# A change to a kernel

A Trainium2 kernel in Tile. Each change is traced through the code before it is run; then its result is given, and at the end why.

## The inputs

From the reference program:

~~~python
D_MODEL = 2048
BATCH = 1
SEQ = 256
DEPTH = 1
N_META = 16
ATTN_HEADS = 8
ATTN_HEAD_DIM = 128
D_ATTN = ATTN_HEADS * ATTN_HEAD_DIM
D_SSM = D_MODEL // 2
SSM_GROUP = 16
SSM_GROUPS = D_SSM // SSM_GROUP
SSM_STATE = 64
D_FF = 5632
CONV_WIDTH = 3
Q_BLOCK = 128
EPS = 1e-6
IN_SPLITS = [D_ATTN, D_ATTN, D_ATTN, ATTN_HEADS, D_SSM, D_MODEL, D_MODEL]
N_IN = sum(IN_SPLITS)
IN_OFFSETS = [int(o) for o in np.cumsum(IN_SPLITS)[:-1]]
kernel_name = "hybrid_s5_forgetting_attn_convffn"
_drawn_inputs = setup_inputs
def setup_inputs(seed: int = 0) -> dict:
    key = jax.random.key(seed)
    ks = jax.random.split(key, 24)
    nrm = lambda k, s, sc: jax.random.normal(k, s, jnp.float32) * sc
    Dp = DEPTH
    n_idx = jnp.arange(SSM_STATE, dtype=jnp.float32)
    return {
        "x": nrm(ks[0], (BATCH, SEQ, D_MODEL), 1.0),
        "meta": nrm(ks[1], (N_META, D_MODEL), 1.0),
        "g_mix": 1.0 + nrm(ks[2], (Dp, D_MODEL), 0.01),
        "w_in": nrm(ks[3], (Dp, D_MODEL, N_IN), D_MODEL ** -0.5),
        "b_f": jax.random.uniform(ks[4], (Dp, ATTN_HEADS), jnp.float32, 1.0, 6.0),
        "lam_re": -0.5 + nrm(ks[5], (Dp, SSM_GROUPS, SSM_STATE), 0.01),
        "lam_im": math.pi * n_idx + nrm(ks[6], (Dp, SSM_GROUPS, SSM_STATE), 0.01),
        "log_dt": jax.random.uniform(ks[7], (Dp, SSM_GROUPS), jnp.float32, math.log(1e-3), math.log(1e-1)),
        "b_re": nrm(ks[8], (Dp, SSM_GROUPS, SSM_STATE, SSM_GROUP), (2 * SSM_GROUP) ** -0.5),
        "b_im": nrm(ks[9], (Dp, SSM_GROUPS, SSM_STATE, SSM_GROUP), (2 * SSM_GROUP) ** -0.5),
        "c_re": nrm(ks[10], (Dp, SSM_GROUPS, SSM_GROUP, SSM_STATE), (2 * SSM_STATE) ** -0.5),
        "c_im": nrm(ks[11], (Dp, SSM_GROUPS, SSM_GROUP, SSM_STATE), (2 * SSM_STATE) ** -0.5),
        "d_skip": nrm(ks[12], (Dp, D_SSM), 1.0),
        "w_glu": nrm(ks[13], (Dp, D_SSM, 2 * D_MODEL), D_SSM ** -0.5),
        "w_attn_o": nrm(ks[14], (Dp, D_ATTN, D_MODEL), D_ATTN ** -0.5),
        "w_out": nrm(ks[15], (Dp, D_MODEL, D_MODEL), D_MODEL ** -0.5),
        "g_ffn": 1.0 + nrm(ks[16], (Dp, D_MODEL), 0.01),
        "w_up": nrm(ks[17], (Dp, D_MODEL, 2 * D_FF), D_MODEL ** -0.5),
        "conv_w": nrm(ks[18], (Dp, CONV_WIDTH, D_FF), CONV_WIDTH ** -0.5),
        "conv_b": nrm(ks[19], (Dp, D_FF), 0.01),
        "w_down": nrm(ks[20], (Dp, D_FF, D_MODEL), D_FF ** -0.5),
        "g_final": 1.0 + nrm(ks[21], (D_MODEL,), 0.01),
    }
def setup_inputs(seed=0):
    import zlib
    import numpy as np
    out = dict(_drawn_inputs(seed))
    spreads = {}
    factors = {'g_mix': 8.0,
     'lam_re': 64.0,
     'lam_im': 38.68,
     'log_dt': 38.832,
     'b_re': 54.008,
     'b_im': 53.864,
     'c_re': 54.44,
     'c_im': 54.864,
     'g_ffn': 32.797,
     'conv_b': 45.794,
     'g_final': 30.56}
    for name, (base, spread) in spreads.items():
        noise = np.random.default_rng([zlib.crc32(name.encode()), seed]).standard_normal(out[name].shape)
        drawn = base * np.exp(spread * noise) if base else spread * noise
        out[name] = __import__('jax').numpy.asarray(drawn.astype(out[name].dtype))
    for name, factor in factors.items():
        out[name] = (out[name] * factor).astype(out[name].dtype)
    return out
~~~

## The kernel

This version passes the check below. Parts that the changes do not touch are left out, as marked.

~~~python
import math
from collections import deque
import numpy as np
import concourse.bass as bass
import concourse.tile as tile
from concourse import mybir
F32 = mybir.dt.float32
F32R = mybir.dt.float32r
I32 = mybir.dt.int32
AF = mybir.ActivationFunctionType
ALU = mybir.AluOpType
PSUM = bass.MemoryType.PSUM
DRAM = bass.MemoryType.DRAM
P = 128
D = 2048
KT = D // P
L = 272
T0 = 14
NT = L - T0
NO = 256
H = 8
QB = 86
QN = 3
S_T = 32
NJ = L // 2
J0 = T0 // 2
NY = NJ - J0
DFF = 5632
FT = DFF // P
EPS = 1e-6
UNIT = 1024
C_GMIX, C_GFFN, C_CW, C_CB, C_DSK, C_LR, C_LI, C_LDT, C_BF, N_PRM = 0, 16, 32, 164, 208, 216, 248, 280, 312, 313
K_ID, K_M16, K_GL, K_SEL, K_ONE, N_CST = 0, 128, 256, 258, 266, 394
U_B = 16
U_GB = U_B + 48
U_AO = U_GB + 32
U_GA = U_AO + 16
U_GLU = U_GA + 32
U_OUT = U_GLU + 32
U_UP = U_OUT + 32
U_DN = U_UP + 4 * FT
N_UNITS = U_DN + 2 * FT
def hybrid_block(tc, hT, wall, wf, prm, cst, bc, gfin, out):
    nc = tc.nc
    V, A, G, PE = nc.vector, nc.scalar, nc.gpsimd, nc.tensor
    pools = {}
    def open_pool(key, **kw):
        cm = tc.tile_pool(name=key, **kw)
        pools[key] = (cm, cm.__enter__())
        return pools[key][1]
    def close_pool(key):
        pools.pop(key)[0].__exit__(None, None, None)
    sched = tc.manual_schedule()
    sched.__enter__()
    const = open_pool("const", bufs=1)
    dram = open_pool("dram", bufs=1, space=DRAM)
    wpool = open_pool("wpool", bufs=1)
    apool = open_pool("apool", bufs=1, side="right")
    LOAD_AHEAD, CAST_AHEAD = 6, 2
# ... lines 60 to 63 left out
    st = {}
    def dv(n=1):
        for _ in range(n):
            if dvq:
                popped[0] += 1
                dvq.popleft()()
    def load(i, parts=1):
        if i >= N_UNITS or i in raws:
            return
        raws[i] = wpool.tile([P, UNIT], F32, tag="raw", name=f"raw{i}", bufs=4)
        n = UNIT // parts
        for c in range(parts):
            nc.sync.dma_start(raws[i][:, c * n:(c + 1) * n], wall[i][:, c * n:(c + 1) * n])
    def cast(i, parts=1):
        if i >= N_UNITS:
            return
        w = raws.pop(i)
        hi = wpool.tile([P, UNIT], F32R, tag="hi", name=f"hi{i}", bufs=3)
        lo = wpool.tile([P, UNIT], F32R, tag="lo", name=f"lo{i}", bufs=3)
        if parts == 1:
            A.copy(hi, w)
        cuts = [0, 344, 688, UNIT] if dvq else [0, UNIT]
        if parts > 1:
            cuts = list(range(0, UNIT + 1, UNIT // parts))
        for a, b in zip(cuts, cuts[1:]):
            if parts > 1:
                A.copy(hi[:, a:b], w[:, a:b])
            V.tensor_sub(lo[:, a:b], w[:, a:b], hi[:, a:b].bitcast(F32))
            dv()
        his[i], los[i] = hi, lo
    csb = const.tile([P, N_CST], F32, name="csb")
    psb = const.tile([P, N_PRM], F32, name="psb")
    ident = csb[:, K_ID:K_ID + P]
    glm = csb[:, K_GL:K_GL + 2]
    ones = csb[:, K_ONE:K_ONE + P]
    hgH = apool.tile([P, KT, L], F32R, name="hgH")
    hgL = apool.tile([P, KT, L], F32R, name="hgL")
    rstd = const.tile([P, L], F32, name="rstd")
    ssq = const.tile([P, L], F32, name="ssq")
    def newton_rsqrt(dst, src, pool, n, tag, emit=lambda f: f()):
        p = dst.shape[0]
        x, nh, t = (pool.tile([p, n], F32, name=tag + c) for c in "xht")
        bi = pool.tile([p, n], I32, name=tag + "i")
        emit(lambda: V.tensor_scalar(x, src, 1.0 / D, EPS, ALU.mult, ALU.add))
        emit(lambda: V.tensor_single_scalar(bi, x.bitcast(I32), 1, ALU.logical_shift_right))
        emit(lambda: V.tensor_scalar(nh, x, -0.5, None, ALU.mult))
        emit(lambda: V.tensor_scalar(dst.bitcast(I32), bi, -1.0, 1597463007.0, ALU.mult, ALU.add))
        for _ in range(3):
            emit(lambda: V.tensor_mul(t, dst, dst))
            emit(lambda: V.tensor_mul(t, t, nh))
            emit(lambda: V.scalar_tensor_tensor(dst, t, 1.5, dst, ALU.add, ALU.mult))
    mix = open_pool("mix", bufs=1)
    agH = mix.tile([P, H, NT], F32R, name="agH")
    agL = mix.tile([P, H, NT], F32R, name="agL")
    gb = mix.tile([P, KT, NT], F32, name="gb")
    fq = mix.tile([QB, QN, H], F32, name="fq")
    nF_d = dram.tile([H, L], F32, name="nF_d")
    ssm = open_pool("ssm", bufs=1)
    u = ssm.tile([P, 8, 2, NJ], F32, name="u")
    acoef = ssm.tile([P, 4, S_T], F32, name="acoef")
    Bc = ssm.tile([P, 2, S_T, 2, 16], F32, name="Bc")
    Cc = ssm.tile([P, 2, S_T, 2, 16], F32, name="Cc")
    K0 = ssm.tile([P, 8, P], F32, name="K0")
# ... lines 127 to 129 left out
    h = pro.tile([P, KT, L], F32, name="h")
    wfs = pro.tile([P, KT, 32], F32, name="wfs")
    bcs = pro.tile([P, 4, S_T, 16], F32, name="bcs")
    cp = open_pool("coef", bufs=1, side="right")
    nc.scalar.dma_start(psb, prm)
    nc.sync.dma_start(h[:, 0:1, :], hT[:, 0:1, :])
    load(0, 4)
    nc.sync.dma_start(h[:, 1:2, :], hT[:, 1:2, :])
    load(1)
    nc.sync.dma_start(h[:, 2:5, :], hT[:, 2:5, :])
    load(2)
    nc.sync.dma_start(h[:, 5:10, :], hT[:, 5:10, :])
    load(3)
    nc.sync.dma_start(h[:, 10:16, :], hT[:, 10:16, :])
    def hg_prep(kt):
        if kt >= KT:
            return
        g = psb[:, C_GMIX + kt:C_GMIX + kt + 1]
        A.activation(hgH[:, kt, :], h[:, kt, :], AF.Copy, scale=g)
        V.scalar_tensor_tensor(hgL[:, kt, :], h[:, kt, :], g, hgH[:, kt, :].bitcast(F32),
                               ALU.mult, ALU.subtract)
        sq = pro.tile([P, L], F32, tag="sq", name=f"sq{kt}", bufs=2)
        A.activation(sq if kt else ssq, h[:, kt, :], AF.Square)
        if kt:
            V.tensor_add(ssq, ssq, sq)
    class Coef:
        def __init__(self, pool, p, n, tag):
            self.pool, self.p, self.n, self.tag, self.k, self.spare = pool, p, n, tag, 0, []
        def new(self):
            if self.spare:
                return self.spare.pop()
            self.k += 1
            return self.pool.tile([self.p, self.n], F32, name=f"{self.tag}{self.k}")
        def free(self, *ts):
            self.spare.extend(ts)
        def ts(self, x, s1, o1, s2=None, o2=None, dst=None):
            r = self.new() if dst is None else dst
            if s2 is None:
                dvq.append(lambda: V.tensor_scalar(r, x, s1, None, o1))
            else:
                dvq.append(lambda: V.tensor_scalar(r, x, s1, s2, o1, o2))
            return r
        def tt(self, x, y, op, dst=None):
            r = self.new() if dst is None else dst
            dvq.append(lambda: V.tensor_tensor(r, x, y, op))
            return r
        def stt(self, x, s, o1, y, o2, dst=None):
            r = self.new() if dst is None else dst
            dvq.append(lambda: V.scalar_tensor_tensor(r, x, s, y, o1, o2))
            return r
        def recip(self, x):
            dvq.append(lambda: V.reciprocal(x, x))
        def horner(self, x, cs):
            q = self.ts(x, cs[0], ALU.mult)
            for c in cs[1:]:
                self.stt(q, c, ALU.add, x, ALU.mult, dst=q)
            return q
        def exp_parts(self, x):
            magic = 12582912.0 + 127.0
            x = self.ts(x, -87.0, ALU.max, 88.0, ALU.min)
            t = self.ts(x, 1.4426950408889634, ALU.mult, magic, ALU.add)
            k = self.ts(t, -magic, ALU.add)
            r = self.stt(k, -0.693359375, ALU.mult, x, ALU.add, dst=x)
            self.stt(k, 2.12194440e-4, ALU.mult, r, ALU.add, dst=r)
            self.free(k)
            em1 = self.horner(r, [1.0 / math.factorial(n) for n in range(8, 0, -1)])
            self.free(r)
            dvq.append(lambda: V.tensor_single_scalar(t.bitcast(I32), t.bitcast(I32), 23, ALU.logical_shift_left))
            return t, em1
        def exp(self, x):
            pw, em1 = self.exp_parts(x)
            self.free(pw)
            return self.stt(em1, 1.0, ALU.add, pw, ALU.mult, dst=em1)
    def queue_coefs():
# ... lines 204 to 207 left out
        c.tt(rd, l2, ALU.add, dst=rd)
# ... lines 209 to 218 left out
        s2 = c.tt(phi, phi, ALU.mult, dst=t)
# ... lines 220 to 227 left out
        c.tt(nr, mm1, ALU.add, dst=nr)
        aim = c.stt(cs_sn, 2.0, ALU.mult, mag, ALU.mult, dst=cs_sn)
        are = c.ts(nr, 1.0, ALU.add, dst=mm1)
        a2r, a2i = acoef[:, 0, :], acoef[:, 3, :]
        w = c.tt(aim, aim, ALU.mult, dst=mag)
        c.tt(are, are, ALU.mult, dst=a2r)
        c.tt(a2r, w, ALU.subtract, dst=a2r)
        c.ts(a2r, 1.0, ALU.mult, dst=acoef[:, 1, :])
        c.stt(are, 2.0, ALU.mult, aim, ALU.mult, dst=a2i)
        c.ts(a2i, -1.0, ALU.mult, dst=acoef[:, 2, :])
        zr = c.tt(nr, lr, ALU.mult)
        c.tt(aim, li, ALU.mult, dst=w)
        c.tt(zr, w, ALU.add, dst=zr)
        c.tt(zr, rd, ALU.mult, dst=zr)
        zi = c.tt(aim, lr, ALU.mult)
        c.tt(nr, li, ALU.mult, dst=w)
        c.tt(zi, w, ALU.subtract, dst=zi)
        c.tt(zi, rd, ALU.mult, dst=zi)
        c.tt(zr, are, ALU.mult, dst=rd)
        c.tt(zi, aim, ALU.mult, dst=w)
        ar = c.tt(rd, w, ALU.subtract, dst=rd)
        c.tt(zr, aim, ALU.mult, dst=w)
        ai = c.tt(zi, are, ALU.mult)
        c.tt(ai, w, ALU.add, dst=ai)
        def cmul(e, tag, dre, dim, xr, xi, yr, yi, conj):
            ca = cp.tile([P, S_T, 16], F32, name="ca" + tag)
            cb = cp.tile([P, S_T, 16], F32, name="cb" + tag)
            q = dvq.append if e is V else (lambda f: f())
            xr, xi = (x.unsqueeze(2).broadcast_to([P, S_T, 16]) for x in (xr, xi))
            q(lambda: e.tensor_tensor(ca, yr, xr, ALU.mult))
            q(lambda: e.tensor_tensor(cb, yi, xi, ALU.mult))
            q(lambda: e.tensor_tensor(dre, ca, cb, ALU.add if conj else ALU.subtract))
            q(lambda: e.tensor_tensor(ca, yi, xr, ALU.mult))
            q(lambda: e.tensor_tensor(cb, yr, xi, ALU.mult))
            q(lambda: e.tensor_tensor(dim, ca, cb, ALU.subtract if conj else ALU.add))
        G.tensor_copy(Cc[:, 0, :, 1, :], bcs[:, 2])
        G.tensor_scalar(Cc[:, 1, :, 1, :], bcs[:, 3], -1.0, None, ALU.mult)
        dvq.append(lambda: cmul(G, "c", Cc[:, 0, :, 0, :], Cc[:, 1, :, 0, :], are, aim,
                                Cc[:, 0, :, 1, :], Cc[:, 1, :, 1, :], True))
        dvq.append(lambda: cmul(G, "a", Bc[:, 0, :, 0, :], Bc[:, 1, :, 0, :], ar, ai, bcs[:, 0], bcs[:, 1], False))
        cmul(V, "b", Bc[:, 0, :, 1, :], Bc[:, 1, :, 1, :], zr, zi, bcs[:, 0], bcs[:, 1], False)
        dvq.append(lambda: st.update(coef=True))
    def bg_step(fine=False):
        for g in list(running):
            if fine and g is not st.get("fine"):
                continue
            try:
                next(g)
            except StopIteration:
                running.remove(g)
    def force(flag):
        while flag not in st:
            dv(2)
            bg_step()
    def forget_gen():
        pf = st["bg"].tile([P, 512], F32, tag="bg", name="pf")
        for r in range(4):
            for j in range(4):
                kt = 4 * r + j
                PE.matmul(pf[32 * j:32 * j + 32, :L], wfs[:, kt, :], h[:, kt, :], start=r == 0, stop=r == 3)
        fsb = fgp.tile([P, L], F32, name="fsb")
        A.copy(fsb, pf[:, :L])
        st["h_free"] = True
        yield
        pf2 = st["bg"].tile([P, 512], F32, tag="bg", name="pf2")
        PE.matmul(pf2[:H, :L], csb[:, K_SEL:K_SEL + H], fsb, start=True, stop=True)
        A.copy(fsb[:H], pf2[:H, :L])
        yield
        c = Coef(fgp, H, L, "fg")
        x = c.tt(fsb[:H], rstd[:H], ALU.mult)
        c.ts(x, psb[:H, C_BF:C_BF + 1], ALU.add, dst=x)
        na = c.stt(x, -1.0, ALU.mult, x, ALU.min)
        e = c.exp(na)
        s = c.ts(e, 2.0, ALU.add, dst=na)
        c.recip(s)
        c.tt(s, e, ALU.mult, dst=s)
        c.free(e)
        s2 = c.tt(s, s, ALU.mult)
        q = c.horner(s2, [1.0 / n for n in range(15, 1, -2)])
        c.stt(q, 1.0, ALU.add, s, ALU.mult, dst=q)
        c.ts(x, 0.0, ALU.min, dst=x)
        c.stt(q, -2.0, ALU.mult, x, ALU.add, dst=x)
        on, F = s, s2
        dvq.append(lambda: V.memset(on, 1.0))
        dvq.append(lambda: V.tensor_tensor_scan(F, on, x, 0.0, ALU.mult, ALU.add))
        nF = c.ts(F, -1.0, ALU.mult, dst=q)
        dvq.append(lambda: nc.sync.dma_start(nF_d, nF))
        dvq.append(lambda: st.update(F=True))
        while "F" not in st:
            yield
        yield
        pt = st["bg"].tile([P, 512], F32, tag="bg", name="pft")
        for i in range(QN):
            PE.transpose(pt[:QB, i * H:(i + 1) * H], F[:, T0 + QB * i:T0 + QB * (i + 1)], ident[:H, :H])
        yield
        A.copy(fq.rearrange("p i h -> p (i h)"), pt[:QB, :QN * H])
        close_pool("fgp")
        st["at"] = open_pool("at", bufs=1, side="right")
        st["forget"] = True
    def attn_gen(hh, q, k, v):
        while "forget" not in st:
            yield
        at, bg = st["at"], st["bg"]
        LK = [T0 + QB * (i + 1) for i in range(QN)]
        CH = [(0, LK[0]), (LK[0], LK[1]), (LK[1], LK[2])]
        fk = at.tile([QB, L], F32, tag="fk", name=f"fk{hh}", bufs=2)
        nc.sync.dma_start(fk, nF_d[hh:hh + 1, :].broadcast_to([QB, L]))
        sa = bg.tile([P, 512], F32, tag="bg", name=f"sa{hh}")
        sb = bg.tile([P, 512], F32, tag="bg", name=f"sb{hh}")
        sc = [sa[:QB, :LK[0]], sa[:QB, LK[0]:LK[0] + LK[1]], sb[:QB, :LK[2]]]
        for i in range(QN):
            PE.matmul(sc[i], q[:, QB * i:QB * (i + 1)], k[:, :LK[i]], start=True, stop=True)
        t = at.tile([QB, QN, L], F32, tag="t", name=f"t{hh}")
        for i in range(QN):
            A.activation(t[:, i, :LK[i]], sc[i], AF.Identity, bias=fq[:, i, hh:hh + 1])
        for i in range(QN):
            diag = t[:, i, LK[i] - QB:LK[i]]
            G.affine_select(diag, diag, pattern=[[-1, QB]], compare_op=ALU.is_ge, fill=-1e30,
                            base=0, channel_multiplier=1)
        pv = bg.tile([P, 512], F32, tag="bg", name=f"pv{hh}")
        for c, (a, b) in enumerate(CH):
            PE.transpose(pv[:b - a, c * P:(c + 1) * P], v[:, a:b], ident)
        st["S", hh] = True
        yield
        vT = at.tile([P, QN, P], F32, tag="vT", name=f"vT{hh}")
        n0 = CH[0][1]
        A.copy(vT[:n0, 0, :], pv[:n0, :P])
        A.copy(vT[:QB, 1:3, :].rearrange("p c d -> p (c d)"), pv[:QB, P:3 * P])
        nm = at.tile([QB, QN], F32, tag="nm", name=f"nm{hh}")
        rs = at.tile([QB, QN], F32, tag="rs", name=f"rs{hh}")
        pr = at.tile([QB, QN, L], F32, tag="pr", name=f"pr{hh}")
        for i in range(QN):
            V.tensor_tensor_reduce(out=t[:, i, :LK[i]], in0=t[:, i, :LK[i]], in1=fk[:, :LK[i]], scale=-1.0,
                                   scalar=3.0e38, op0=ALU.add, op1=ALU.min, accum_out=nm[:, i:i + 1])
            dv()
        for i in range(QN):
            A.activation(pr[:, i, :LK[i]], t[:, i, :LK[i]], AF.Exp, scale=-1.0, bias=nm[:, i:i + 1],
                         accum_out=rs[:, i:i + 1])
        yield
        V.reciprocal(rs, rs)
# ... lines 368 to 372 left out
        pa = bg.tile([P, 512], F32, tag="bg", name=f"pa{hh}")
        pb = bg.tile([P, 512], F32, tag="bg", name=f"pb{hh}")
# ... lines 375 to 378 left out
        pT = at.tile([P, 2, NT], F32, tag="pT", name=f"pT{hh}")
# ... lines 380 to 382 left out
        po = bg.tile([P, 512], F32, tag="bg", name=f"po{hh}")
# ... lines 384 to 391 left out
    def ssm_gen():
# ... lines 393 to 398 left out
        u2 = up.tile([P, 16, NJ], F32, name="u2")
# ... lines 400 to 405 left out
        Hs = st["hp"].tile([P, 2, S_T, NJ + 1], F32, name="Hs")
# ... lines 407 to 409 left out
        for t in range(16 + 3):
            if 0 <= t - 3 < 16:
                pr = t - 3
                for s2, pe_ in enumerate(pes[pr]):
                    A.copy(Hs[:, :, 2 * pr + s2, 1:], pe_[:, :2 * NJ].rearrange("p (r j) -> p r j", r=2))
                r = 64 * (pr % 2)
                V.tensor_mul(K0[r:r + 64, pr // 2, :].rearrange("p (a b) -> p a b", a=4),
# ... lines 417 to 420 left out
            if t < 16:
                bds[t] = up.tile([P, 2, 4, 2, 16], F32, tag="bd", name=f"bd{t}", bufs=3)
                for ri in range(2):
                    src = Bc[:, ri, 2 * t:2 * t + 2].rearrange("p s h c -> p (s h) c")
                    G.tensor_mul(bds[t][:, ri], src.unsqueeze(2).broadcast_to([P, 4, 2, 16]),
                                 glm.unsqueeze(1).unsqueeze(3).broadcast_to([P, 4, 2, 16]))
            if 0 <= t - 1 < 16:
                pt = st["bg"].tile([P, 512], F32, tag="bg", name=f"bt{t}")
                for ri in range(2):
                    PE.transpose(pt[:, ri * P:(ri + 1) * P], bds[t - 1][:, ri].rearrange("p a g c -> p (a g c)"), ident)
                bts[t - 1] = up.tile([P, 2, P], F32, tag="btS", name=f"btS{t}", bufs=2)
                A.copy(bts[t - 1].rearrange("p r n -> p (r n)"), pt[:, :2 * P])
            if 0 <= t - 2 < 16:
                pr = t - 2
                bt, bd = bts.pop(pr), bds.pop(pr)
                pes[pr] = []
                for s2 in range(2):
                    pe_ = st["bg"].tile([P, 512], F32, tag="bg", name=f"pe{t}_{s2}")
                    pes[pr].append(pe_)
                    rows = slice(64 * s2, 64 * s2 + 64)
                    for ri in range(2):
                        PE.matmul(pe_[:, ri * NJ:(ri + 1) * NJ], bt[rows, ri, :], u2[rows, pr, :], start=True, stop=True)
                for s2 in range(2):
                    s = 2 * pr + s2
                    r = 32 * (s % 4)
                    for ri in range(2):
                        rhs = Cc[:, ri, s, 1, :].unsqueeze(1).broadcast_to([P, 2, 16])
                        PE.matmul(pes[pr][0][r:r + 32, 2 * NJ:2 * NJ + 32],
                                  bd[:, ri, 2 * s2 + 1].rearrange("p g c -> p (g c)"), rhs,
                                  start=ri == 0, stop=ri == 1)
            yield
        close_pool("ssmu")
        sp = open_pool("scan", bufs=1)
        def step(j):
            pq = {}
            def g1():
                pq["p"] = sp.tile([P, 4, S_T], F32, tag="sp", name=f"sp{j}", bufs=2)
                V.tensor_mul(pq["p"][:, 0:2], Hs[:, :, :, j], acoef[:, 0:2])
                V.tensor_mul(pq["p"][:, 2:4], Hs[:, 1::-1, :, j], acoef[:, 2:4])
            def g2():
                pq["q"] = sp.tile([P, 2, S_T], F32, tag="sq", name=f"sq_{j}", bufs=2)
                V.tensor_add(pq["q"], pq["p"][:, 0:2], pq["p"][:, 2:4])
            def g3():
                V.tensor_add(Hs[:, :, :, j + 1], Hs[:, :, :, j + 1], pq["q"])
            return [g1, g2, g3]
        st["fine"] = None
        st["scan"] = True
        for j in range(1, NJ):
            dvq.extend(step(j))
        while dvq or "ao" not in st:
            yield
        del st["scan"]
        yield
        cts, pys, ys = {}, {}, {}
        for t in range(8 + 4):
            if t < 8:
                cts[t] = sp.tile([P, 2, 8, 2, 16], F32, tag="ct", name=f"ct{t}", bufs=2)
                for ri in range(2):
                    src = Cc[:, ri, 4 * t:4 * t + 4].rearrange("p s h c -> p (s h) c")
                    G.tensor_mul(cts[t][:, ri], src.unsqueeze(2).broadcast_to([P, 8, 2, 16]),
                                 glm.unsqueeze(1).unsqueeze(3).broadcast_to([P, 8, 2, 16]))
            if 0 <= t - 1 < 8:
                mt = t - 1
                ct = cts.pop(mt)
                py = st["bg"].tile([P, 512], F32, tag="bg", name=f"py{mt}")
                PE.matmul(py[:, 0:NY], K0[:, mt, :], u[:, mt, 0, J0:], start=True, stop=False)
                for ph in range(2):
                    for ri in range(2):
                        for s4 in range(4):
                            PE.matmul(py[32 * s4:32 * s4 + 32, ph * NY:(ph + 1) * NY],
                                      ct[:, ri, 2 * s4 + ph].rearrange("p g c -> p (g c)"),
                                      Hs[:, ri, 4 * mt + s4, J0 + ph:NJ + ph], start=ri == 0 and ph == 1, stop=ri == 1)
                pys[mt] = py
            if 0 <= t - 2 < 8:
                mt = t - 2
                y = sp.tile([P, 2, NY], F32, tag="y", name=f"y{mt}", bufs=3)
                V.scalar_tensor_tensor(y, u[:, mt, :, J0:], psb[:, C_DSK + mt:C_DSK + mt + 1],
                                       pys.pop(mt)[:, :NT].rearrange("p (h j) -> p h j", h=2), ALU.mult, ALU.add)
                w = sp.tile([P, 2, NY], F32, tag="w", name=f"w{mt}", bufs=3)
                A.activation(w, y, AF.Square)
                ys[mt] = (y, w)
            if 0 <= t - 3 < 8:
# ... lines 503 to 507 left out
            if 0 <= t - 4 < 8:
                mt = t - 4
                y, w = ys.pop(mt)
                V.tensor_mul(w, w, y)
                A.copy(agH[:, mt, :].rearrange("p (j h) -> p h j", h=2), w)
                V.tensor_sub(agL[:, mt, :].rearrange("p (j h) -> p h j", h=2), w,
                             agH[:, mt, :].rearrange("p (j h) -> p h j", h=2).bitcast(F32))
            yield
        close_pool("scan")
        close_pool("hp")
        st["ssm"] = True
    posts = deque()
    cur = [0]
    def rate(i):
        if "scan" in st:
            return -(-len(dvq) // max(1, U_GLU - 16 - i))
        return 7
    def begin_unit():
        i = cur[0]
        popped[0] = 0
        cast(i + CAST_AHEAD)
        load(i + LOAD_AHEAD)
        while posts and "rstd" in st:
            posts.popleft()()
            dv()
        n = rate(i)
        while dvq and popped[0] < n:
            dv()
        return his.pop(i), los.pop(i)
    def end_unit(post=None):
        bg_step()
        if post is not None:
            posts.append(post)
        cur[0] += 1
    def tile_mm(ps, xH, xL, kts, cols):
        n = cols.stop - cols.start
        for k0 in range(0, kts, 8):
            hi, lo = begin_unit()
            for kk in range(8):
                k = k0 + kk
                w = slice(kk * P, (kk + 1) * P)
                PE.matmul(ps[:, :n], hi[:, w], xH[:, k, cols], start=k == 0, stop=False)
                PE.matmul(ps[:, :n], hi[:, w], xL[:, k, cols], start=False, stop=False)
                PE.matmul(ps[:, :n], lo[:, w], xH[:, k, cols], start=False, stop=k == kts - 1)
                if kk == 3:
                    bg_step(True)
            if k0 + 8 < kts:
                end_unit()
    def mm_bank(name):
        return st["mm"].tile([P, 512], F32, tag="mm", name=name)
    psA = open_pool("psA", bufs=1, space=PSUM)
    pu = [psA.tile([P, 512], F32, name=f"pu{m}") for m in range(8)]
    hg_prep(0)
    cast(0, 4)
    load(4)
    hg_prep(1)
    cast(1)
    load(5)
    for kt in range(KT):
        hg_prep(kt + 2)
        if kt == 1:
            nc.scalar.dma_start(wfs, wf)
            nc.scalar.dma_start(csb, cst)
            nc.scalar.dma_start(bcs, bc)
            gm = psb[:, C_GMIX:C_GMIX + KT].unsqueeze(2).broadcast_to([P, KT, 32])
            queue_coefs()
        if kt == 6:
            dvq.appendleft(lambda: V.tensor_mul(wfs, wfs, gm))
        hi, lo = begin_unit()
        for m in range(8):
            w = slice(m * P, (m + 1) * P)
            PE.matmul(pu[m][:, :L], hi[:, w], hgH[:, kt, :], start=kt == 0, stop=False)
            PE.matmul(pu[m][:, :L], hi[:, w], hgL[:, kt, :], start=False, stop=False)
            PE.matmul(pu[m][:, :L], lo[:, w], hgH[:, kt, :], start=False, stop=kt == KT - 1)
        end_unit()
    half = L // 2
    for m in range(2):
        PE.matmul(pu[m][:, L:L + half], ones, ssq[:, m * half:(m + 1) * half], start=True, stop=True)
    ss2 = pro.tile([P, L], F32, name="ss2")
    for m in range(2):
        A.copy(ss2[:, m * half:(m + 1) * half], pu[m][:, L:L + half])
    for m in range(8):
        A.copy(u[:, m].rearrange("p h j -> p j h"), pu[m][:, :L].rearrange("p (j h) -> p j h", h=2))
    ops = []
    newton_rsqrt(rstd, ss2, pro, L, "nr", ops.append)
    ops.append(lambda: st.update(rstd=True))
    for m in range(8):
        um = u[:, m].rearrange("p h j -> p j h")
        ops.append(lambda um=um: V.tensor_mul(um, um, rstd.rearrange("p (j h) -> p j h", h=2)))
    ops.append(lambda: st.update(u=True))
    dvq.extendleft(reversed(ops))
    close_pool("psA")
    st["mm"] = open_pool("mm", bufs=3, space=PSUM, reuse_waits="tile")
    st["bg"] = open_pool("bg", bufs=5, space=PSUM, reuse_waits="tile")
    sg = ssm_gen()
    running.extend([forget_gen(), sg])
    def evac_scaled(dst, ps, cols, scale=None):
        def f():
            n = cols.stop - cols.start
            if scale is None:
                V.tensor_mul(dst, ps[:, :n], rstd[:, cols])
            else:
                V.scalar_tensor_tensor(dst, ps[:, :n], scale, rstd[:, cols], ALU.mult, ALU.mult)
        return f
    everything, tail = slice(0, L), slice(T0, L)
    for hh in range(H):
        if hh >= 2:
            force(("S", hh - 2))
        k = qp.tile([P, L], F32, tag="k", name=f"k{hh}", bufs=2)
        v = qp.tile([P, L], F32, tag="v", name=f"v{hh}", bufs=2)
        q = qp.tile([P, NT], F32, tag="q", name=f"q{hh}", bufs=2)
        for dst, cols, scale, nm in ((k, everything, None, "k"), (v, everything, None, "v"),
                                     (q, tail, P ** -0.5, "q")):
# ... lines 621 to 632 left out
    ga = ga_p.tile([P, KT, NT], F32, name="ga")
# ... lines 634 to 637 left out
        def f(m=m, ps=ps):
            V.tensor_mul(gb[:, m, :], ps[:, :NT], gb[:, m, :])
# ... lines 640 to 647 left out
    for m in range(KT):
        psa = mm_bank(f"ps_ya{m}")
        tile_mm(psa, agH, agL, H, slice(0, NT))
        def fa(m=m):
            A.activation(ga[:, m, :], ga[:, m, :], AF.Sigmoid)
# ... lines 653 to 655 left out
        def fb(m=m, psa=psa, psb_=psb_):
            s = ep.tile([P, NT], F32, tag="s", name=f"s{m}")
            A.activation(s, psb_[:, :NT], AF.Sigmoid)
            V.tensor_mul(ga[:, m, :], psa[:, :NT], ga[:, m, :])
            V.tensor_mul(s, s, ga[:, m, :])
            V.tensor_add(s, s, gb[:, m, :])
            A.copy(hgH[:, m, :NT], s)
            V.tensor_sub(hgL[:, m, :NT], s, hgH[:, m, :NT].bitcast(F32))
# ... lines 664 to 671 left out
    h2T = fpool.tile([P, 2, D], F32, name="h2T")
    mid = fpool.tile([P, FT, NO], F32, name="mid")
    gfb = fpool.tile([P, D], F32, name="gfb")
    nc.sync.dma_start(gfb, gfin.broadcast_to([P, D]))
    xpool = open_pool("xpool", bufs=1)
    h2H = xpool.tile([P, KT, NT], F32R, name="h2H")
    h2L = xpool.tile([P, KT, NT], F32R, name="h2L")
    hrs = {}
    def load_h(m):
        if m < KT:
            hrs[m] = xpool.tile([P, NT], F32, tag="hr", name=f"hr{m}", bufs=4)
            nc.sync.dma_start(hrs[m], hT[:, m, T0:])
    load_h(0)
    load_h(1)
    def transpose_gen(m, h2):
        pt = st["bg"].tile([P, 512], F32, tag="bg", name=f"ht{m}")
        yield
        for tt in range(2):
            PE.transpose(pt[:, tt * P:(tt + 1) * P], h2[:, 2 + tt * P:2 + (tt + 1) * P], ident)
        yield
        A.copy(h2T[:, :, m * P:(m + 1) * P], pt[:, :2 * P].rearrange("p (a b) -> p a b", a=2))
    for m in range(KT):
        load_h(m + 2)
        ps = mm_bank(f"ps_o{m}")
        tile_mm(ps, hgH, hgL, KT, slice(0, NT))
        def f(m=m, ps=ps):
            g = psb[:, C_GFFN + m:C_GFFN + m + 1]
            h2 = xpool.tile([P, NT], F32, tag="h2", name=f"h2_{m}", bufs=3)
            V.tensor_add(h2, ps[:, :NT], hrs.pop(m))
            A.activation(h2H[:, m, :], h2, AF.Copy, scale=g)
            V.scalar_tensor_tensor(h2L[:, m, :], h2, g, h2H[:, m, :].bitcast(F32), ALU.mult, ALU.subtract)
            if m:
                sq = xpool.tile([P, NT], F32, tag="sq", name=f"sq2_{m}", bufs=2)
                A.activation(sq, h2, AF.Square)
                V.tensor_add(ssq[:, :NT], ssq[:, :NT], sq)
            else:
                A.activation(ssq[:, :NT], h2, AF.Square)
            running.append(transpose_gen(m, h2))
        end_unit(f)
    while posts:
        posts.popleft()()
    close_pool("apool")
    def norm_gen():
        pn = st["bg"].tile([P, 512], F32, tag="bg", name="pn")
        PE.matmul(pn[:, :NT], ones, ssq[:, :NT], start=True, stop=True)
        st.pop("rstd")
        yield
        newton_rsqrt(rstd[:, :NT], pn[:, :NT], xpool, NT, "n2", dvq.append)
        dvq.append(lambda: st.update(rstd=True))
    mids = {}
    def mid_prep(k):
        if k < FT:
            mH = fpool.tile([P, NO], F32R, tag="mH", name=f"mH{k}", bufs=3)
            mL = fpool.tile([P, NO], F32R, tag="mL", name=f"mL{k}", bufs=3)
            A.copy(mH, mid[:, k, :])
            V.tensor_sub(mL, mid[:, k, :], mH.bitcast(F32))
            mids[k] = (mH, mL)
    for j in range(FT):
# ... lines 730 to 736 left out
        gs = xpool.tile([P, NT], F32, tag="gs", name=f"gs{j}", bufs=2)
        c0 = xpool.tile([P, NO], F32, tag="c0", name=f"c0_{j}", bufs=2)
        def fg_(j=j, psg=psg, gs=gs, c0=c0):
            cw = [psb[:, C_CW + t * FT + j:C_CW + t * FT + j + 1] for t in range(3)]
            V.tensor_mul(gs, psg[:, :NT], rstd[:, :NT])
            A.activation(c0, gs[:, 0:NO], AF.Identity, scale=cw[0], bias=psb[:, C_CB + j:C_CB + j + 1])
            V.scalar_tensor_tensor(c0, gs[:, 1:NO + 1], cw[1], c0, ALU.mult, ALU.add)
            V.scalar_tensor_tensor(c0, gs[:, 2:NO + 2], cw[2], c0, ALU.mult, ALU.add)
            A.activation(c0, c0, AF.Silu)
        end_unit(fg_)
        psu = mm_bank(f"ps_u{j}")
        tile_mm(psu, h2H, h2L, KT, slice(2, NT))
        def fu(j=j, psu=psu, c0=c0):
            V.tensor_mul(mid[:, j, :], psu[:, :NO], rstd[:, 2:NT])
            V.tensor_mul(mid[:, j, :], mid[:, j, :], c0)
        end_unit(fu)
    while posts:
        posts.popleft()()
    close_pool("bg")
    close_pool("mm")
    close_pool("xpool")
    yp = open_pool("yp", bufs=1)
    psO = open_pool("psO", bufs=1, space=PSUM, reuse_waits="tile")
    po = [[None] * 4 for _ in range(2)]
    for nb in (3, 2, 1, 0):
        for tt in range(2):
            po[tt][nb] = psO.tile([P, 512], F32, name=f"po{tt}_{nb}")
    R = 3
    first_late = N_UNITS - 2 * R
    late = {}
    def cast_late(i):
        w = yp.tile([P, UNIT], F32, tag="rawl", name=f"rawl{i}", bufs=2)
        nc.sync.dma_start(w, wall[i])
        hi = yp.tile([P, UNIT], F32R, name=f"hl{i}")
        lo = yp.tile([P, UNIT], F32R, name=f"ll{i}")
        A.copy(hi, w)
        V.tensor_sub(lo, w, hi.bitcast(F32))
        late[i] = hi, lo
    def down(o, k, t, hi, lo, c, last):
        mH, mL = mids[k]
        PE.matmul(o, mH[:, t], hi[:, c], start=k == 0, stop=False)
        PE.matmul(o, mH[:, t], lo[:, c], start=False, stop=False)
        PE.matmul(o, mL[:, t], hi[:, c], start=False, stop=last)
    tok = [slice(tt * P, (tt + 1) * P) for tt in range(2)]
    nxt = first_late
    for k in range(FT - R):
        mid_prep(k + 2)
        for half in range(2):
            i = cur[0]
            if i + CAST_AHEAD < first_late:
                cast(i + CAST_AHEAD)
            if i + LOAD_AHEAD < first_late:
                load(i + LOAD_AHEAD)
            if i >= first_late - 14 and (first_late - 1 - i) % 2 == 0 and nxt < N_UNITS:
                cast_late(nxt)
                nxt += 1
            while posts:
                posts.popleft()()
            hi, lo = his.pop(i), los.pop(i)
            for tt in range(2):
                for nb in range(2):
                    down(po[tt][2 * half + nb], k, tok[tt], hi, lo, slice(nb * 512, (nb + 1) * 512), False)
            end_unit()
        del mids[k]
    for k in range(FT - R + 2, FT):
        mid_prep(k)
    while nxt < N_UNITS:
        cast_late(nxt)
        nxt += 1
    for tt in range(2):
        sums = yp.tile([P, 4], F32, name=f"sums{tt}")
        tot = yp.tile([P, 1], F32, name=f"tot{tt}")
        r3 = yp.tile([P, 1], F32, name=f"r3{tt}")
        for nb in range(4):
            c = slice(nb * 512, (nb + 1) * 512)
            ch = slice((nb % 2) * 512, (nb % 2) * 512 + 512)
            for k in range(FT - R, FT):
                hi, lo = late[first_late + 2 * (k - FT + R) + nb // 2]
                down(po[tt][nb], k, tok[tt], hi, lo, ch, k == FT - 1)
            h3 = h2T[:, tt, c]
            V.tensor_add(h3, po[tt][nb], h3)
            sq = yp.tile([P, 512], F32, tag="sqf", name=f"sqf{tt}{nb}", bufs=2)
            A.activation(sq, h3, AF.Square, accum_out=sums[:, nb:nb + 1])
            V.tensor_mul(h3, h3, gfb[:, c])
        V.tensor_reduce(tot, sums, mybir.AxisListType.X, ALU.add)
        newton_rsqrt(r3, tot, yp, 1, f"n3{tt}")
        for nb in range(4):
            c = slice(nb * 512, (nb + 1) * 512)
            if nb % 2 == 0:
                V.tensor_scalar(h2T[:, tt, c], h2T[:, tt, c], r3, None, ALU.mult)
            else:
                A.activation(h2T[:, tt, c], h2T[:, tt, c], AF.Copy, scale=r3)
            nc.sync.dma_start(out[tok[tt], c], h2T[:, tt, c])
    for key in reversed(list(pools)):
        close_pool(key)
    sched.__exit__(None, None, None)
def _units(w):
    k, m = w.shape
    t = w.reshape(k // 1024, 8, P, m // P, P)
    return t.transpose(3, 0, 2, 1, 4).reshape(-1, P, UNIT)
def _cols(v):
    return np.asarray(v).reshape(-1, P).T
def _states(a):
    a = np.asarray(a)
    a = a.reshape((S_T, P) + a.shape[2:])
    return np.moveaxis(a, 0, 1)
def layout(x, meta, g_mix, w_in, b_f, lam_re, lam_im, log_dt, b_re, b_im, c_re, c_im, d_skip,
           w_glu, w_attn_o, w_out, g_ffn, w_up, conv_w, conv_b, w_down, g_final):
# ... lines 845 to 852 left out
    wall = np.concatenate([wu.reshape(KT, P, UNIT), _units(kvq), _units(wgb), _units(np.asarray(w_attn_o)[0]),
                           _units(wga), _units(glu), _units(np.asarray(w_out)[0]), _units(up),
                           np.asarray(w_down)[0].reshape(FT, P, 2, UNIT).transpose(0, 2, 1, 3).reshape(-1, P, UNIT)])
# ... lines 856 to 875 left out
_INS = ["hT", "wall", "wf", "prm", "cst", "bc", "gfin"]
def kernel(**inputs):
# ... lines 878 to 882 left out
    for name in _INS:
        a = np.ascontiguousarray(arrs[name])
        arrays[f"in_{name}_dram"] = a
        args.append(nc.dram_tensor(f"in_{name}_dram", a.shape, mybir.dt.from_np(a.dtype), kind="ExternalInput").ap())
    o = nc.dram_tensor("out_0_dram", (NO, D), F32, kind="ExternalOutput").ap()
# ... lines 888 to 892 left out
~~~

## The check

Each version is built for the chip and then run in the instruction-level simulator with its race detector on. The run must end, and the outputs must be finite and agree with the reference within bounds. A version can fail by a data race, a semaphore race, a deadlock, NaN or inf, wrong values, a read of memory that it has not written, or a refusal by the build. The simulator fills memory that was never written with NaN and refuses most reads of bytes that still belong to an earlier tile. Tile gives a tile its slot at its first write; tiles of one tag take their slots in the order in which the code first writes them, while other ready work may be reordered; a deadlock over slots is found when the kernel is built.

## Change 1, to the kernel above

~~~diff
--- before.py
+++ after.py
@@ -87,7 +87,7 @@
             cuts = list(range(0, UNIT + 1, UNIT // parts))
         for a, b in zip(cuts, cuts[1:]):
             if parts > 1:
-                A.copy(hi[:, a:b], w[:, a:b])
+                V.tensor_copy(hi[:, a:b], w[:, a:b])
             V.tensor_sub(lo[:, a:b], w[:, a:b], hi[:, a:b].bitcast(F32))
             dv()
         his[i], los[i] = hi, lo
@@ -148,6 +148,9 @@
         A.activation(hgH[:, kt, :], h[:, kt, :], AF.Copy, scale=g)
         V.scalar_tensor_tensor(hgL[:, kt, :], h[:, kt, :], g, hgH[:, kt, :].bitcast(F32),
                                ALU.mult, ALU.subtract)
+    def hg_square(kt):
+        if kt >= KT:
+            return
         sq = pro.tile([P, L], F32, tag="sq", name=f"sq{kt}", bufs=2)
         A.activation(sq if kt else ssq, h[:, kt, :], AF.Square)
         if kt:
@@ -280,7 +283,7 @@
             dv(2)
             bg_step()
     def forget_gen():
-        pf = st["bg"].tile([P, 512], F32, tag="bg", name="pf")
+        pf = st["bgA"].tile([P, 512], F32, tag="bg", name="pf")
         for r in range(4):
             for j in range(4):
                 kt = 4 * r + j
@@ -289,7 +292,7 @@
         A.copy(fsb, pf[:, :L])
         st["h_free"] = True
         yield
-        pf2 = st["bg"].tile([P, 512], F32, tag="bg", name="pf2")
+        pf2 = st["bgA"].tile([P, 512], F32, tag="bg", name="pf2")
         PE.matmul(pf2[:H, :L], csb[:, K_SEL:K_SEL + H], fsb, start=True, stop=True)
         A.copy(fsb[:H], pf2[:H, :L])
         yield
@@ -316,7 +319,7 @@
         while "F" not in st:
             yield
         yield
-        pt = st["bg"].tile([P, 512], F32, tag="bg", name="pft")
+        pt = st["bgA"].tile([P, 512], F32, tag="bg", name="pft")
         for i in range(QN):
             PE.transpose(pt[:QB, i * H:(i + 1) * H], F[:, T0 + QB * i:T0 + QB * (i + 1)], ident[:H, :H])
         yield
@@ -325,16 +328,17 @@
         st["at"] = open_pool("at", bufs=1, side="right")
         st["forget"] = True
     def attn_gen(hh, q, k, v):
-        while "forget" not in st:
+        while "forget" not in st or hh and ("attn", hh - 1) not in st:
             yield
-        at, bg = st["at"], st["bg"]
+        at, bg = st["at"], st["bgA"]
         LK = [T0 + QB * (i + 1) for i in range(QN)]
         CH = [(0, LK[0]), (LK[0], LK[1]), (LK[1], LK[2])]
         fk = at.tile([QB, L], F32, tag="fk", name=f"fk{hh}", bufs=2)
         nc.sync.dma_start(fk, nF_d[hh:hh + 1, :].broadcast_to([QB, L]))
         sa = bg.tile([P, 512], F32, tag="bg", name=f"sa{hh}")
         sb = bg.tile([P, 512], F32, tag="bg", name=f"sb{hh}")
-        sc = [sa[:QB, :LK[0]], sa[:QB, LK[0]:LK[0] + LK[1]], sb[:QB, :LK[2]]]
+        sc = [sa[:QB, :LK[0]], sb[:QB, :LK[1]], sa[:QB, LK[0]:LK[0] + LK[2]]]
+        vc = [sa[:LK[0], 384:512], sb[:QB, 256:384], sb[:QB, 384:512]]
         for i in range(QN):
             PE.matmul(sc[i], q[:, QB * i:QB * (i + 1)], k[:, :LK[i]], start=True, stop=True)
         t = at.tile([QB, QN, L], F32, tag="t", name=f"t{hh}")
@@ -344,15 +348,14 @@
             diag = t[:, i, LK[i] - QB:LK[i]]
             G.affine_select(diag, diag, pattern=[[-1, QB]], compare_op=ALU.is_ge, fill=-1e30,
                             base=0, channel_multiplier=1)
-        pv = bg.tile([P, 512], F32, tag="bg", name=f"pv{hh}")
         for c, (a, b) in enumerate(CH):
-            PE.transpose(pv[:b - a, c * P:(c + 1) * P], v[:, a:b], ident)
+            PE.transpose(vc[c], v[:, a:b], ident)
         st["S", hh] = True
         yield
         vT = at.tile([P, QN, P], F32, tag="vT", name=f"vT{hh}")
         n0 = CH[0][1]
-        A.copy(vT[:n0, 0, :], pv[:n0, :P])
-        A.copy(vT[:QB, 1:3, :].rearrange("p c d -> p (c d)"), pv[:QB, P:3 * P])
+        A.copy(vT[:n0, 0, :], vc[0])
+        A.copy(vT[:QB, 1:3, :].rearrange("p c d -> p (c d)"), sb[:QB, 256:512])
         nm = at.tile([QB, QN], F32, tag="nm", name=f"nm{hh}")
         rs = at.tile([QB, QN], F32, tag="rs", name=f"rs{hh}")
         pr = at.tile([QB, QN, L], F32, tag="pr", name=f"pr{hh}")
@@ -425,7 +428,7 @@
                     G.tensor_mul(bds[t][:, ri], src.unsqueeze(2).broadcast_to([P, 4, 2, 16]),
                                  glm.unsqueeze(1).unsqueeze(3).broadcast_to([P, 4, 2, 16]))
             if 0 <= t - 1 < 16:
-                pt = st["bg"].tile([P, 512], F32, tag="bg", name=f"bt{t}")
+                pt = st["bgS"].tile([P, 512], F32, tag="bg", name=f"bt{t}")
                 for ri in range(2):
                     PE.transpose(pt[:, ri * P:(ri + 1) * P], bds[t - 1][:, ri].rearrange("p a g c -> p (a g c)"), ident)
                 bts[t - 1] = up.tile([P, 2, P], F32, tag="btS", name=f"btS{t}", bufs=2)
@@ -435,7 +438,7 @@
                 bt, bd = bts.pop(pr), bds.pop(pr)
                 pes[pr] = []
                 for s2 in range(2):
-                    pe_ = st["bg"].tile([P, 512], F32, tag="bg", name=f"pe{t}_{s2}")
+                    pe_ = st["bgS"].tile([P, 512], F32, tag="bg", name=f"pe{t}_{s2}")
                     pes[pr].append(pe_)
                     rows = slice(64 * s2, 64 * s2 + 64)
                     for ri in range(2):
@@ -482,7 +485,7 @@
             if 0 <= t - 1 < 8:
                 mt = t - 1
                 ct = cts.pop(mt)
-                py = st["bg"].tile([P, 512], F32, tag="bg", name=f"py{mt}")
+                py = st["bgS"].tile([P, 512], F32, tag="bg", name=f"py{mt}")
                 PE.matmul(py[:, 0:NY], K0[:, mt, :], u[:, mt, 0, J0:], start=True, stop=False)
                 for ph in range(2):
                     for ri in range(2):
@@ -521,7 +524,7 @@
     def rate(i):
         if "scan" in st:
             return -(-len(dvq) // max(1, U_GLU - 16 - i))
-        return 7
+        return 4 if i < 2 * U_B else 6
     def begin_unit():
         i = cur[0]
         popped[0] = 0
@@ -557,14 +560,20 @@
         return st["mm"].tile([P, 512], F32, tag="mm", name=name)
     psA = open_pool("psA", bufs=1, space=PSUM)
     pu = [psA.tile([P, 512], F32, name=f"pu{m}") for m in range(8)]
+    warm = const.tile([P, 1], F32, name="warm")
+    V.memset(warm, 0.0)
+    A.activation(warm, warm, AF.Square)
     hg_prep(0)
     cast(0, 4)
     load(4)
     hg_prep(1)
     cast(1)
     load(5)
+    hg_square(0)
+    hg_square(1)
     for kt in range(KT):
         hg_prep(kt + 2)
+        hg_square(kt + 2)
         if kt == 1:
             nc.scalar.dma_start(wfs, wf)
             nc.scalar.dma_start(csb, cst)
@@ -598,7 +607,8 @@
     dvq.extendleft(reversed(ops))
     close_pool("psA")
     st["mm"] = open_pool("mm", bufs=3, space=PSUM, reuse_waits="tile")
-    st["bg"] = open_pool("bg", bufs=5, space=PSUM, reuse_waits="tile")
+    st["bgA"] = open_pool("bgA", bufs=2, space=PSUM, reuse_waits="tile")
+    st["bgS"] = open_pool("bgS", bufs=3, space=PSUM, reuse_waits="tile")
     sg = ssm_gen()
     running.extend([forget_gen(), sg])
     def evac_scaled(dst, ps, cols, scale=None):
@@ -684,7 +694,7 @@
     load_h(0)
     load_h(1)
     def transpose_gen(m, h2):
-        pt = st["bg"].tile([P, 512], F32, tag="bg", name=f"ht{m}")
+        pt = st["bgS"].tile([P, 512], F32, tag="bg", name=f"ht{m}")
         yield
         for tt in range(2):
             PE.transpose(pt[:, tt * P:(tt + 1) * P], h2[:, 2 + tt * P:2 + (tt + 1) * P], ident)
@@ -712,7 +722,7 @@
         posts.popleft()()
     close_pool("apool")
     def norm_gen():
-        pn = st["bg"].tile([P, 512], F32, tag="bg", name="pn")
+        pn = st["bgA"].tile([P, 512], F32, tag="bg", name="pn")
         PE.matmul(pn[:, :NT], ones, ssq[:, :NT], start=True, stop=True)
         st.pop("rstd")
         yield
@@ -752,7 +762,8 @@
         end_unit(fu)
     while posts:
         posts.popleft()()
-    close_pool("bg")
+    close_pool("bgS")
+    close_pool("bgA")
     close_pool("mm")
     close_pool("xpool")
     yp = open_pool("yp", bufs=1)
@@ -764,9 +775,14 @@
     R = 3
     first_late = N_UNITS - 2 * R
     late = {}
+    lraw = {}
+    def load_late(i):
+        if i < N_UNITS:
+            lraw[i] = yp.tile([P, UNIT], F32, tag="rawl", name=f"rawl{i}", bufs=2)
+            nc.sync.dma_start(lraw[i], wall[i])
     def cast_late(i):
-        w = yp.tile([P, UNIT], F32, tag="rawl", name=f"rawl{i}", bufs=2)
-        nc.sync.dma_start(w, wall[i])
+        load_late(i + 1)
+        w = lraw.pop(i)
         hi = yp.tile([P, UNIT], F32R, name=f"hl{i}")
         lo = yp.tile([P, UNIT], F32R, name=f"ll{i}")
         A.copy(hi, w)
@@ -779,6 +795,7 @@
         PE.matmul(o, mL[:, t], hi[:, c], start=False, stop=last)
     tok = [slice(tt * P, (tt + 1) * P) for tt in range(2)]
     nxt = first_late
+    load_late(nxt)
     for k in range(FT - R):
         mid_prep(k + 2)
         for half in range(2):
@@ -803,30 +820,48 @@
     while nxt < N_UNITS:
         cast_late(nxt)
         nxt += 1
-    for tt in range(2):
-        sums = yp.tile([P, 4], F32, name=f"sums{tt}")
+    def finish_block(tt, nb, o, c, k):
+        h3 = h2T[:, tt, c]
+        V.tensor_add(h3, o, h3)
+        n = c.stop - c.start
+        sq = yp.tile([P, 512], F32, tag="sqf", name=f"sqf{tt}{k}", bufs=2)
+        A.activation(sq[:, :n], h3, AF.Square, accum_out=sums[tt][:, k:k + 1])
+        V.tensor_mul(h3g[tt][:, c], h3, gfb[:, c])
+    def finish_norm(tt):
         tot = yp.tile([P, 1], F32, name=f"tot{tt}")
         r3 = yp.tile([P, 1], F32, name=f"r3{tt}")
+        ops = [lambda: V.tensor_reduce(tot, sums[tt], mybir.AxisListType.X, ALU.add)]
+        newton_rsqrt(r3, tot, yp, 1, f"n3{tt}", ops.append)
         for nb in range(4):
             c = slice(nb * 512, (nb + 1) * 512)
-            ch = slice((nb % 2) * 512, (nb % 2) * 512 + 512)
+            e = nc.sync if nb % 2 else nc.scalar
+            def f(c=c, nb=nb):
+                if nb % 2:
+                    V.tensor_scalar(h3g[tt][:, c], h3g[tt][:, c], r3, None, ALU.mult)
+                else:
+                    A.activation(h3g[tt][:, c], h3g[tt][:, c], AF.Copy, scale=r3)
+                nc.sync.dma_start(out[tok[tt], c], h3g[tt][:, c])
+            ops.append(f)
+        return ops
+    sums = [yp.tile([P, 5], F32, name=f"sums{tt}") for tt in range(2)]
+    h3g = [yp.tile([P, D], F32, name=f"h3g{tt}") for tt in range(2)]
+    later = []
+    for tt in range(2):
+        V.memset(sums[tt], 0.0)
+        blocks = [(nb, 0, 512) for nb in range(4)]
+        for k_, (nb, a, b) in enumerate(blocks):
+            c = slice(nb * 512 + a, nb * 512 + b)
+            ch = slice((nb % 2) * 512 + a, (nb % 2) * 512 + b)
             for k in range(FT - R, FT):
                 hi, lo = late[first_late + 2 * (k - FT + R) + nb // 2]
-                down(po[tt][nb], k, tok[tt], hi, lo, ch, k == FT - 1)
-            h3 = h2T[:, tt, c]
-            V.tensor_add(h3, po[tt][nb], h3)
-            sq = yp.tile([P, 512], F32, tag="sqf", name=f"sqf{tt}{nb}", bufs=2)
-            A.activation(sq, h3, AF.Square, accum_out=sums[:, nb:nb + 1])
-            V.tensor_mul(h3, h3, gfb[:, c])
-        V.tensor_reduce(tot, sums, mybir.AxisListType.X, ALU.add)
-        newton_rsqrt(r3, tot, yp, 1, f"n3{tt}")
-        for nb in range(4):
-            c = slice(nb * 512, (nb + 1) * 512)
-            if nb % 2 == 0:
-                V.tensor_scalar(h2T[:, tt, c], h2T[:, tt, c], r3, None, ALU.mult)
-            else:
-                A.activation(h2T[:, tt, c], h2T[:, tt, c], AF.Copy, scale=r3)
-            nc.sync.dma_start(out[tok[tt], c], h2T[:, tt, c])
+                down(po[tt][nb][:, a:b], k, tok[tt], hi, lo, ch, k == FT - 1)
+            finish_block(tt, nb, po[tt][nb][:, a:b], c, k_)
+            for _ in range(5):
+                if later:
+                    later.pop(0)()
+        later = finish_norm(tt)
+    for f in later:
+        f()
     for key in reversed(list(pools)):
         close_pool(key)
     sched.__exit__(None, None, None)
~~~

### Trace

1. Hunks in order.
   - `cast`: the partial-cast `hi` copy moves to VectorE.
   - `hg_prep` splits; `hg_square` writes `sq` and `ssq`.
   - `forget_gen`: three tiles move to `bgA`.
   - `attn_gen`: new wait key `("attn", hh-1)`, pool `bgA`, `sc`/`vc` layout in `sa` and `sb`, `pv` removed.
   - `ssm_gen`: `bt`, `pe`, `py` go to `bgS`.
   - `rate`: 7 becomes 4 (below unit 32) or 6.
   - `warm` is added; the squares are emitted later.
   - Pool `bg` (5 banks) becomes `bgA` 2 plus `bgS` 3.
   - `ht` uses `bgS`, `pn` uses `bgA`; two closes.
   - `load_late` prefetches `rawl`.
   - Tail: `h3g`, `sums` [P, 5], and the queue `later`.

2. `V.tensor_copy(hi[:, a:b], w[:, a:b])` runs only for `cast(0, 4)`. It writes F32R in SBUF from F32 in SBUF, legal for VectorE, which already writes F32R in `lo` and `hgL`. The subtract that reads `hi` is a same-engine read after write; Tile generates that wait. Only the 1024 columns of unit 0 are affected.

3. Is `ssq` written before it is read? `hg_square(0)` writes `ssq` by Square. `hg_square(1)` then adds `sq1`, and the loop adds kt 2..15. The last call with work is at kt=13; kt=14 and 15 return. The `ones` matmul follows the loop. Each `sq` is written, then read at once, so its two slots rotate. `warm` is memset before its Square, and `const` gains 32 bytes.

4. Attention banks. `LK` = 100, 186, 272; `CH` widths are 100, 86, 86.
   - `sa` holds score 0 in columns 0..99, score 2 in 100..371, and `vc[0]` in 384..511.
   - `sb` holds score 1 in 0..185, `vc[1]` in 256..383 and `vc[2]` in 384..511.
   - Nothing overlaps, and each bank ends at column 512 (2 KiB). `sc[1]` is `sb[:QB, :186]` and `sc[2]` is 272 wide, matching the matmul widths.
   - The copy `sb[:QB, 256:512]` covers chunks 1 and 2 contiguously, as `vT[:QB, 1:3, :]` expects.

5. Do `start=True` writes sharing a bank destroy a result? The Trainium skill, on PSUM, says `first_mm` clears the has-written bits of the bank and quadrants, not the data. Every score matmul is a one-shot group with `stop=True`, and the transposes accumulate nothing, so no open sum exists. The transposes now write `sa` and `sb` while ScalarE may be reading scores there. That would be a bank collision if unordered, but both are accesses to one Tile tensor, and Tile serializes same-bank pairs of two engines. The race question closes.

6. `bgA` has 2 slots. `pf`, `pf2`, `pft` are used one after another: each is read by `A.copy` before the next is written. In a head: `sa` and `sb` fill both. Their last readers (activations and the two `vT` copies) are emitted before `pa` and `pb` are created. `po` is created after `pT`; the lines that evacuate `pa` and `pb` (380 to 382) and the rest of the head are left out and are not guessed at. Two heads cannot both hold banks, because head hh yields until `("attn", hh - 1)` is in `st`. The line that sets that key is not printed. If nothing set it, `force(("S", 1))` would loop for ever; the printed lines do not show that, and the setter may sit in lines 384 to 391.

7. Does serialising heads starve `force(("S", hh-2))`? At hh=2 it needs head 0 only. At hh=7 it needs `S` of head 5, hence head 4 finished, whose k, v and q are already emitted or queued as posts. `force` itself calls `bg_step`, so heads advance. No circular need appears.

8. `bgS` has 3 slots. At t=0 no bank is used; at t=1 `bt1` takes one.
   - t=2: `bt2` and `pe2_0`, `pe2_1` make three, with `bt1` already copied.
   - t=3: both `pe2` tiles are copied to `Hs`, with the `K0` product reading the corner, before `bt3`; then again 1 + 2.
   - t=17: no `bt`, two `pe`. t=18: only reads.
   - A `bt` is copied before the next one is created, so the maximum is three live. Lines 417 to 420 are left out.
   - `py`: `py(mt+1)` is written before `py(mt)` is read, two live.
   - `ht{m}` is written at one step and copied at the next, and generators arrive two units apart, so one is live. The scan must finish before `py`, so the users do not overlap. Closed by counting.

9. Banks: 3 + 2 + 3 = 8. Closing order `bgS`, `bgA`, `mm` reverses opening.

10. The lower rate: posts run only with `"rstd" in st`, and they hold the only readers of `mm` banks (3 slots). Does a fourth bank come first? At loop end the queue front gets 4 + 9 = 13 Newton ops plus the flag, 14. Each unit from 16 pops 4 (`cast` gives 3 of them): 4, 8, 12, 16 after unit 19. Posts run at unit 20. Banks: k0 in 16-17, v0 in 18-19, q0 in 20-21, and the fourth at 22. Closed with two units to spare.

11. Same question for `norm_gen` at rate 6. `st.pop("rstd")` must precede the first gate post at the third up unit, or values would already be wrong. In the latest case the pop is at the end of unit 1 and the ops are queued at the end of unit 2. Pops of 6, 12, 18 in units 3, 4, 5 set the flag, so posts run at the start of unit 6. The fourth bank `ps_u1` is written after that `begin_unit`. It closes, narrowly. Lines 730 to 736 are left out.

12. FIFO order keeps coefficient ops ahead of forget ops, so a slower pop rate does not reorder `coef` and `F`.

13. `rawl`, 2 slots: `load_late(first_late)` fills one; `cast_late(i)` loads i+1, then reads i. Loading i+2 happens in `cast_late(i+1)`, after i's copy and subtract were emitted. The sixth cast calls `load_late(N_UNITS)`, which the guard skips. Every `lraw.pop(i)` finds its key.

14. Tail. `sums[tt]` is memset over 5 columns, and columns 0..3 are written by `accum_out`. Column 4 stays 0, so the reduce reads no unwritten memory. `h3g` is written in all four 512-column blocks before scaling. `later` for tt=0 has 1 + 13 + 4 = 18 closures; the four blocks of tt=1 pop up to 20, so all 18 run before `later` is overwritten. The closures hold `tt` as a parameter and `c`, `nb` as defaults. The last `for f in later` emits token block 1.

15. Space at the tail, per partition: const about 5,012; `wpool` 16,384 + 24,576 = 40,960; `fpool` 16,384 + 45,056 + 8,192 + 6,144 = 75,776; `yp` 8,192 + 49,152 + 4,096 + 16,384 plus under 1 KiB of small tiles. That is about 200,000 of about 212,800 bytes, over 12 KiB free if the earlier pools are closed, as the tight output phase implies.

16. Weighing: no printed line gives a certain fault. The riskiest new accesses are the `vc` transposes into the score banks, closed by disjoint columns and same-tensor ordering, and the two-slot `bgA`, closed by the head guard. The residual doubt is the unseen setter of `("attn", hh)` and the unseen `pa`/`pb` reads; a failure there would be a hang. The forecast is a pass.

Verdict before the run: it passes the check (chance of passing: 86 in 100).

### Result

The version passed the check.

## Why change 1 passed

A near version deadlocked:

~~~text
DeadlockException: Deadlock detected!
Tile raw34_1763 (needed by I-1764, InstDMACopy from kernel.py::76) is waiting for a slot of tag 'raw' of pool 'wpool' (bufs=4); all of that tag's slots are held by raw30_1179, raw31_1216, raw32_1253, raw33_1290.
Tile t1_1738 (needed by I-1739, InstActivation from kernel.py::345) is waiting for a slot of tag 't' of pool 'at' (bufs=1); all of that tag's slots are held by t0_1714.
Tile pv1_1751 (needed by I-1752, InstMatmult from kernel.py::352) is waiting for a slot of tag 'bg' of pool 'bg' (bufs=5); all of that tag's slots are held by pe15_0_1697, pe15_1_1700, pv0_1727, sa1_1733, sb1_1734.
[cut]
~~~

From that version to this one (the hunks that bear on the fault; 9 others are left out):

~~~diff
--- before.py
+++ after.py
@@ -329,7 +329,7 @@
         st["forget"] = True
     def attn_gen(hh, q, k, v):
-        while "forget" not in st:
+        while "forget" not in st or hh and ("attn", hh - 1) not in st:
             yield
-        at, bg = st["at"], st["bg"]
+        at, bg = st["at"], st["bgA"]
         LK = [T0 + QB * (i + 1) for i in range(QN)]
         CH = [(0, LK[0]), (LK[0], LK[1]), (LK[1], LK[2])]
@@ -338,5 +338,6 @@
         sa = bg.tile([P, 512], F32, tag="bg", name=f"sa{hh}")
         sb = bg.tile([P, 512], F32, tag="bg", name=f"sb{hh}")
-        sc = [sa[:QB, :LK[0]], sa[:QB, LK[0]:LK[0] + LK[1]], sb[:QB, :LK[2]]]
+        sc = [sa[:QB, :LK[0]], sb[:QB, :LK[1]], sa[:QB, LK[0]:LK[0] + LK[2]]]
+        vc = [sa[:LK[0], 384:512], sb[:QB, 256:384], sb[:QB, 384:512]]
         for i in range(QN):
             PE.matmul(sc[i], q[:, QB * i:QB * (i + 1)], k[:, :LK[i]], start=True, stop=True)
@@ -348,13 +349,12 @@
             G.affine_select(diag, diag, pattern=[[-1, QB]], compare_op=ALU.is_ge, fill=-1e30,
                             base=0, channel_multiplier=1)
-        pv = bg.tile([P, 512], F32, tag="bg", name=f"pv{hh}")
         for c, (a, b) in enumerate(CH):
-            PE.transpose(pv[:b - a, c * P:(c + 1) * P], v[:, a:b], ident)
+            PE.transpose(vc[c], v[:, a:b], ident)
         st["S", hh] = True
         yield
         vT = at.tile([P, QN, P], F32, tag="vT", name=f"vT{hh}")
         n0 = CH[0][1]
-        A.copy(vT[:n0, 0, :], pv[:n0, :P])
-        A.copy(vT[:QB, 1:3, :].rearrange("p c d -> p (c d)"), pv[:QB, P:3 * P])
+        A.copy(vT[:n0, 0, :], vc[0])
+        A.copy(vT[:QB, 1:3, :].rearrange("p c d -> p (c d)"), sb[:QB, 256:512])
         nm = at.tile([QB, QN], F32, tag="nm", name=f"nm{hh}")
         rs = at.tile([QB, QN], F32, tag="rs", name=f"rs{hh}")
@@ -439,5 +439,5 @@
                 pes[pr] = []
                 for s2 in range(2):
-                    pe_ = st["bg"].tile([P, 512], F32, tag="bg", name=f"pe{t}_{s2}")
+                    pe_ = st["bgS"].tile([P, 512], F32, tag="bg", name=f"pe{t}_{s2}")
                     pes[pr].append(pe_)
                     rows = slice(64 * s2, 64 * s2 + 64)
@@ -608,5 +608,6 @@
     close_pool("psA")
     st["mm"] = open_pool("mm", bufs=3, space=PSUM, reuse_waits="tile")
-    st["bg"] = open_pool("bg", bufs=5, space=PSUM, reuse_waits="tile")
+    st["bgA"] = open_pool("bgA", bufs=2, space=PSUM, reuse_waits="tile")
+    st["bgS"] = open_pool("bgS", bufs=3, space=PSUM, reuse_waits="tile")
     sg = ssm_gen()
     running.extend([forget_gen(), sg])
~~~

The riskiest place is the start of the attention heads. A head's first stage writes its score banks and `t`, then yields. The last readers of `t` and the `vT` copies come in the next stage. In the near version every head waited only for `while "forget" not in st`, so heads 0 and 1 could both run their first stage in one `bg_step`.

The message fits this. `t1` waits for the single slot of tag `t`, held by `t0`, whose remaining readers the code writes later. `pv1` waits while `pe15_0`, `pe15_1`, `pv0`, `sa1` and `sb1` hold all five slots of `bg`. `pv0` is likewise read only in head 0's next stage. The wait of `raw34` is likely a consequence.

In the passing version `or hh and ("attn", hh - 1) not in st` holds head 1 back until head 0 has set its key, so `t0` and head 0's banks have their readers first. Putting the value transposes into columns 384 to 511 of `sa` and 256 to 511 of `sb` removes `pv`. Split pools of 2 and 3 keep `pe` tiles from occupying attention banks.

The deciding rule is from the code and message: under a manual schedule, a slot's release must not depend on code written, on the same engine, after the instruction that needs it. Which of these edits alone would suffice was not run.

On a chip. No chip run of this version is shown, and a pass in the simulator leaves that open.

The trace in hindsight. Step 6 decided it: "Two heads cannot both hold banks", because of the new key; step 8 added the count of at most three live banks in `bgS`. The trace did not name tag `t` with its one slot, which the near version's message shows as a second wait closed by the same guard. Recounted: 12 of the 14 queue entries are popped by the end of unit 18, and the three pops inside `cast` at unit 19 reach the flag before that unit's `while posts` line, so posts run at unit 19; the tail queue has 18 closures against 20 pops; the space sum is 199,568 bytes plus small tiles. Step 10 is therefore one unit late with "Posts run at unit 20" and "two units to spare" (three remain before unit 22), and step 11 is late in the same way: in its latest case the flag falls in the `cast` of unit 5, so posts run in unit 5 and not at the start of unit 6. Both errors are on the cautious side and leave the conclusions standing. The pass settles the doubts about the unseen setter of `("attn", hh)` and the unseen `pa` and `pb` reads in step 6. Step 11 rested on lines left out for where `norm_gen` starts, step 15 on earlier pools being closed.

To carry over. When several generators share single-slot or few-slot tags under a manual schedule, check that no generator writes a tile before the code has written the last reader of the tile whose slot it needs, including when one flag releases two generators in the same step.
